# A change to a kernel

A Trainium2 kernel in raw Bass. Each change is traced through the code before it is run; then its result is given, and at the end why.

## The inputs

From the reference program:

~~~python
D_MODEL = 1024
BATCH = 1
SEQ = 256
DEPTH = 1
CHUNK = 64
CONV_CH = D_MODEL
CONV_K = 31
D_INNER = 2 * D_MODEL
HEAD_DIM = 64
N_HEADS = D_INNER // HEAD_DIM
N_GROUPS = 8
HEADS_PER_GROUP = N_HEADS // N_GROUPS
D_STATE = 128
SSM_CONV_K = 4
XBC_CH = D_INNER + 2 * N_GROUPS * D_STATE
FFN_HIDDEN = ((8 * D_MODEL // 3 + 255) // 256) * 256
RMS_EPS = 1e-6
LN_EPS = 1e-5
OFF_Z = 2 * CONV_CH
OFF_XBC = OFF_Z + D_INNER
OFF_DT = OFF_XBC + XBC_CH
OFF_GATE = OFF_DT + N_HEADS
IN_COLS = OFF_GATE + 2 * D_MODEL
LRU_HEADS = 16
LRU_HEAD_DIM = 64
D_LRU = LRU_HEADS * LRU_HEAD_DIM
SC_GROUPS = 8
SC_GROUP_DIM = 64
D_SC = SC_GROUPS * SC_GROUP_DIM
D_MIX = D_LRU + D_SC
D_IN = 2 * D_LRU + 3 * D_SC
LRU_CONV_WIDTH = 4
SC_CONV_WIDTH = 3
RG_C = 8.0
D_FF = 3 * D_MODEL
FFN_CONV_WIDTH = 3
EPS = 1e-6
_drawn_inputs = setup_inputs
def setup_inputs(seed=0):
    out = dict(first_inputs(seed))
    for name, value in second_inputs(seed + 1).items():
        if name != "x":
            out[name + "_2"] = value
    return out
def setup_inputs(seed=0):
    import zlib
    import numpy as np
    out = dict(_drawn_inputs(seed))
    spreads = {}
    factors = {'gate_b': 8.0,
     'glu_b': 4.783,
     'conv_ln_b': 5.726,
     'conv_pw_b': 3.452,
     'ssm_conv_b': 2.689,
     'norm1_g_2': 5.926,
     'lru_conv_b_2': 27.568,
     'lru_ba_2': 64.0,
     'lru_bx_2': 64.0,
     'norm2_g_2': 46.376,
     'final_g_2': 7.493}
    for name, (base, spread) in spreads.items():
        noise = np.random.default_rng([zlib.crc32(name.encode()), seed]).standard_normal(out[name].shape)
        drawn = base * np.exp(spread * noise) if base else spread * noise
        out[name] = jnp.asarray(drawn.astype(out[name].dtype))
    for name, factor in factors.items():
        out[name] = (out[name] * factor).astype(out[name].dtype)
    return out
~~~

## The kernel

This version passes the check below. Parts that the changes do not touch are left out, as marked.

~~~python
from contextlib import ExitStack
import numpy as np
import concourse.bass as bass
from concourse import mybir
F32 = mybir.dt.float32
F32R = mybir.dt.float32r
ALU = mybir.AluOpType
ACT = mybir.ActivationFunctionType
P = 128
T = 256
D = 1024
KD = D // P
TT = T // P
PIECE = 8 * P
RING = 8
LEAD = 6
PAIRS = RING // 2
CONV_K = 31
PAD = CONV_K - 1
GROUPS = 8
# ... lines 21 to 25 left out
FFN = 2816
KF = FFN // P
D_LRU = 1024
D_SC = 512
KSC = D_SC // P
LRU_K = 4
# ... lines 32 to 35 left out
RMS_EPS = 1e-6
LN_EPS = 1e-5
RG_C = 8.0
GLU0 = 0
SSM0 = GLU0 + 2 * KD
TURN0 = SSM0 + 6
EARLY = 3
LOOP0 = TURN0 + 6 + EARLY
GATES0 = LOOP0 + 8 * (GROUPS - 2)
TAIL0 = GATES0 + 2 * KD - EARLY + 2
TURN_IN, TURN_GATE = (0, 1, 3, 4, 6, 8), (2, 5, 7)
IN_AT, OUT_AT = (0, 1, 3, 4, 5, 7), (2, 6)
GATE_AT = [n for n in range(TAIL0 - GATES0) if n not in OUT_AT]
PW0 = TAIL0 + 2
MIX0 = PW0 + KD
UP1 = MIX0 + KD
DOWN1 = UP1 + 2 * KF
LRUX0 = DOWN1 + KF
SC0 = LRUX0 + KD
LRUG0 = SC0 + 3 * KSC
OUT2 = LRUG0 + KD
UP2 = OUT2 + KD + KSC
# ... lines 58 to 64 stand in the diff
PARAMS = [("mix_pre_g", KD), ("glu_b", 2 * KD), ("conv_dw_w", KD * CONV_K), ("conv_dw_b", KD),
          ("conv_ln_g", KD), ("conv_ln_b", KD), ("conv_pw_b", KD), ("ssm_conv_w", 32 * SSM_K),
# ... lines 67 to 79 left out
    last = loop + 8 * (GROUPS - 2)
# ... lines 81 to 87 left out
        turn = dict(zip(IN_AT + OUT_AT, packed[0] + packed[1]))
# ... lines 89 to 94 left out
def drained_by(g, s):
    if isinstance(g, int) and g < 2:
        return 6 + TURN_IN[s] + 1 if g else s + 1
    return g * 6 + (EARLY + s + 1)
# ... lines 99 to 106 stand in the diff
    def value(self):
        return self.n if self.turn is None else self.n + self.per * self.turn
    def up(self, instruction):
        instruction.then_inc(self.sem, 1)
        self.n += 1
        return self.value()
    def enter(self, turn, per):
        self.turn, self.per, self.start = turn, per, self.n
    def leave(self, turns):
        assert self.n - self.start == self.per, (self.n - self.start, self.per)
        self.n, self.turn = self.start + self.per * turns, None
def hybrid_kernel(nc, x_in, weights, params_in, w_dt, lru_w, consts, out):
    cs_dram = nc.dram_tensor("cs_dram", [HEADS + HPG, T], F32).ap()
    stack = ExitStack()
    with stack:
        def sb(name, shape, dt=F32, scope=stack):
            return scope.enter_context(nc.sbuf_tensor(name, shape, dt))
        def sem(name):
            return stack.enter_context(nc.semaphore(name))
        raw = sb("raw", [P, RING, PIECE])
        w_hi = sb("w_hi", [P, RING, PIECE], F32R)
        w_lo = sb("w_lo", [P, RING, PIECE], F32R)
        x = sb("x", [P, KD, T])
        h_hi = sb("h_hi", [P, KD, T], F32R)
        h_lo = sb("h_lo", [P, KD, T], F32R)
# ... lines 132 to 134 left out
        zero = sb("zero", [P, P], F32R)
        mean = sb("mean", [P, T])
        sq_sum = sb("sq_sum", [P, 2, T])
        moment = sb("moment", [P, TT])
# ... lines 139 to 144 stand in the diff
        s1 = ExitStack()
        v = sb("v", [P, KD, PAD + T], scope=s1)
# ... lines 147 to 150 left out
        sq_wide = sb("sq_wide", [P, KD, PAD + T])
# ... lines 152 to 175 left out
        s5 = ExitStack()
        ig = sb("ig", [P, KD, T], scope=s5)
# ... lines 178 to 193 stand in the diff
        rs, rs2 = mean[:, :], sq_sum[:, 1, :]
        A = [stack.enter_context(nc.psum_tensor(f"A{i}", [P, 512], F32)) for i in range(4)]
# ... lines 196 to 201 stand in the diff
            return DOWN1 + 2 * KD + (DOWN1_REST * (m | 1) + DOWN1_REST - 1) // 8 + 1
        def out2_done(m):
# ... lines 204 to 211 stand in the diff
        hi_ready, lo_ready, pieces_done = sem("hi_ready"), sem("lo_ready"), sem("pieces_done")
        constants_written = sem("constants_written")
        squares_ready, sums_ready, squares_summed = sem("squares_ready"), sem("sums_ready"), sem("squares_summed")
        mean_ready, scale_ready, rstd_ready = sem("mean_ready"), sem("scale_ready"), sem("rstd_ready")
        staged, stage_hi, operand_ready = sem("staged"), sem("stage_hi"), sem("operand_ready")
        act_steps, dve_steps, pool_steps = sem("act_steps"), sem("dve_steps"), sem("pool_steps")
        dt_raw_ready, dt_raw_used, cs_ready, tok_psum, scale_read = (
            sem("dt_raw_ready"), sem("dt_raw_used"), sem("cs_ready"), sem("tok_psum"), sem("scale_read"))
        gates_ready, rs_ready, rs2_ready, scaled = sem("gates_ready"), sem("rs_ready"), sem("rs2_ready"), sem("scaled")
# ... lines 221 to 228 left out
        conv_sum_ready, centred, conv_norm, mix_drained = (
            sem("conv_sum_ready"), sem("centred"), sem("conv_norm"), sem("mix_drained"))
        x_new, lru_w_loaded, c_ready, sp_exp = sem("x_new"), sem("lru_w_loaded"), sem("c_ready"), sem("sp_exp")
        copied, xp_ready, bd_ready, bd_drained, a_ready, m2_ready, mult_ready, gelu_ready = (
# ... lines 233 to 238 stand in the diff
        def dcol(name, c):
            return par[:, bass.ds(c + AT[name], 1)]
# ... lines 241 to 263 left out
        def _(pool):
            nc.gpsimd.memset(half[:, :], -0.5).then_inc(constants_written, 1)
            nc.gpsimd.memset(zero[:, :].bitcast(F32), 0.0).then_inc(constants_written, 1)
            nc.gpsimd.memset(v[:, :, 0:PAD], 0.0).then_inc(constants_written, 1)
            nc.gpsimd.memset(ubuf[:, :, 0:SSM_K - 1], 0.0).then_inc(constants_written, 1)
            pool.wait_ge(constants_written, 4)
# ... lines 270 to 298 stand in the diff
            mm = nc.tensor.matmul
            def tile(slot, j, hi, lo, dst, first, last, free=False):
                wh = w_hi[:, slot, j * P:(j + 1) * P]
                wl = w_lo[:, slot, j * P:(j + 1) * P]
                mm(dst, wh, lo, start=first, stop=False, skip_group_check=free)
                mm(dst, wh, hi, start=False, stop=False, skip_group_check=free)
                return mm(dst, wl, hi, start=False, stop=last, skip_group_check=free)
            def native_loaded(p, turn=0):
                pe.wait_ge(loaded[p % RING], 16 * (p // RING + 1) + 16 * turn)
# ... lines 308 to 314 left out
            def chunk_piece(p, turn, dst, hi, lo, operand=None):
                pe.wait_ge(lo_ready, split_order(p, turn))
                for k in range(KD):
                    if operand is not None:
                        pe.wait_ge(operand_ready, operand + k + 1)
                    ins = tile(p % RING, k, hi[:, k, :], lo[:, k, :], dst, k == 0, k == KD - 1)
                ins.then_inc(pieces_done, 1)
# ... lines 322 to 325 left out
            def first_two(p, operand):
                pe.wait_ge(lo_ready, split_order(p + 1))
                for k in range(KD):
                    pe.wait_ge(operand_ready, operand + k + 1)
                    for j in range(2):
# ... lines 331 to 339 stand in the diff
                        spread_scale(norm_n)
                    ins = tile((p + 2) % RING, k, h_hi[:, k, :], h_lo[:, k, :], A[2][:, 0:T], k == 0, k == KD - 1)
                ins.then_inc(pieces_done, 1)
            def summed_squares(n):
                pe.wait_ge(squares_summed, n)
                for t in range(TT):
                    ins = mm(sums[:, t:t + 1], sq_sum[:, 0, t * P:(t + 1) * P], ones[:, 0:1], start=True, stop=True)
                ins.then_inc(sums_ready, 1)
# ... lines 348 to 434 left out
            def out_piece(p, turn, g, c):
                native_loaded(p, turn)
                pe.wait_ge(scale_read, g + 2)
                for m in range(KD):
                    ins = mm(acc_out(m), raw[:, p % RING, m * P:(m + 1) * P], yn[:, c, :], start=False, stop=False,
                             skip_group_check=True)
                ins.then_inc(pieces_done, 1)
            chain = {1: cb, 2: x_transposes, 3: y_products, 4: y_sums, 5: y_scale}
            def group_turn(g, base, t):
                for s in range(6):
                    single(base + IN_AT[s], 6 + EARLY + s, t, g)
                    if s in (1, 4):
# ... lines 447 to 453 stand in the diff
                    first_chain[n](0)
            with pe.Fori(0, GROUPS - 2) as i:
# ... lines 456 to 487 left out
            def up_pair(base, j, turn, read=None, n=None):
                for half_ in range(2):
# ... lines 490 to 496 stand in the diff
                up_pair(UP1, j, 0, staged, STAGED_FFN1 + j - 1)
# ... lines 498 to 516 left out
            for n in range(DOWN1_REST * KD):
                p = DOWN1 + 2 * KD + n // 8
                m, k = n // DOWN1_REST, n % DOWN1_REST
                if n % 8 == 0:
                    pe.wait_ge(lo_ready, split_order(p))
                if m == 0:
                    pe.wait_ge(operand_ready, done1 + 2 * KD + k + 1)
                ins = tile(p % RING, n % 8, hid_hi[:, 2 * KD + k, :], hid_lo[:, 2 * KD + k, :], acc_out(m),
# ... lines 525 to 559 stand in the diff
            ops += KD
            for n in range(KSC * KD):
# ... lines 562 to 584 stand in the diff
            for j in range(2, 4):
                up_pair(UP2, j, 0, pairs_drained, KD + j - 1)
            with pe.Fori(1, UP2_TURNS) as i:
                for j in range(4):
# ... lines 589 to 595 stand in the diff
            F = nc.scalar.activation
            own = Count(act_steps)
            def split_hi(p, turn=0):
                if p >= PIECES or p in NATIVE:
                    return
                s = p % RING
                act.wait_ge(loaded[s], 16 * (p // RING + 1) + 16 * turn)
                if p >= RING:
                    act.wait_ge(pieces_done, p + 1 - RING + 8 * turn)
                F(w_hi[:, s, :], raw[:, s, :], ACT.Copy).then_inc(hi_ready, 1)
            def split_stage(n, dst, turn=0, per=0):
                act.wait_ge(staged, n + 1 + per * turn)
                F(dst, stage[:, n % 2, :], ACT.Copy).then_inc(stage_hi, 1)
# ... lines 609 to 644 left out
            def drain_input(s, o, p, turn):
                act.wait_ge(pieces_done, p + 1 + 8 * turn)
                if s < 4:
                    F(ubuf[:, s, SSM_K - 1:], ring(o), ACT.Copy).then_inc(drained, 1)
                else:
                    F(zs[:, s - 4, :], ring(o), ACT.Silu).then_inc(drained, 1)
# ... lines 651 to 667 left out
            def silu_bc(g):
                for j in (0, 1):
                    act.wait_ge(conv_ready, 4 * g + (j + 1))
                    F(gb[:, j, :], gb[:, j, :], ACT.Silu).then_inc(silu_ready, 1)
            def silu_x(g):
                for j in (2, 3):
                    act.wait_ge(conv_ready, 4 * g + (j + 1))
                    F(gb[:, j, :], gb[:, j, :], ACT.Silu).then_inc(silu_ready, 1)
# ... lines 676 to 689 left out
            act.wait_ge(scale_read, 1)
# ... lines 691 to 728 stand in the diff
                        first_taps(1)
                    if n in TURN_GATE:
# ... lines 731 to 740 stand in the diff
                group_turn(i + 1, LOOP0, i)
# ... lines 742 to 769 stand in the diff
            for h in range(2):
                F(gates[:, h * KD:(h + 1) * KD, :], gates[:, h * KD:(h + 1) * KD, :], ACT.Sigmoid).then_inc(gates_ready, 1)
            staged_n = KD
            for m in range(KD):
                split_hi(PW0 + m + LEAD)
            def copy_and_square(src, dst_copy, dst_square):
# ... lines 776 to 778 left out
                F(dst_square, src, ACT.Square).then_inc(squares_ready, 1)
            for m in range(KD):
                split_hi(MIX0 + m + LEAD)
                act.wait_ge(pieces_done, MIX0 + m + 1)
# ... lines 783 to 792 stand in the diff
                    F(h_hi[:, c, :], x[:, c, :], ACT.Identity, scale=col(gain, c)).then_inc(stage_hi, 1)
                    F(sq_wide[:, c, 0:T], x[:, c, :], ACT.Square).then_inc(squares_ready, 1)
                act.wait_ge(rstd_ready, norm_n)
# ... lines 796 to 804 left out
            with act.Fori(0, UP1_TURNS) as i:
                for j in range(4):
                    ffn_pair(UP1 + 2 * j, i, i * 4 + (staged_n + j),
                             hid_hi[:, bass.ds(i * 4 + j, 1), :].rearrange("p a t -> p (a t)"), True)
# ... lines 809 to 860 stand in the diff
                F(h_hi[:, k, :], staging(k), ACT.Copy).then_inc(stage_hi, 1)
# ... lines 862 to 898 left out
        def _(dve):
            V = nc.vector
            own = Count(dve_steps)
            def after(value):
                dve.wait_ge(dve_steps, value)
            def split_lo(p, turn=0):
                if p >= PIECES or p in NATIVE:
                    return
                s = p % RING
                dve.wait_ge(hi_ready, split_order(p, turn))
                V.tensor_tensor(w_lo[:, s, :], raw[:, s, :], w_hi[:, s, :].bitcast(F32), ALU.subtract).then_inc(lo_ready, 1)
# ... lines 910 to 918 stand in the diff
                    if dyn:
# ... lines 920 to 941 left out
            def add_parts(c):
                own.up(V.tensor_tensor(sum_of(c), part[:, 0], part[:, 1], ALU.add))
# ... lines 944 to 956 left out
            def sum_squares(src, n0):
                for c in range(KD):
                    add_square(src, n0, c)
                add_squares_up()
# ... lines 961 to 975 left out
            def log1p_first(e, t1, t2, t3, t4):
                after(own.up(V.tensor_scalar(t1, e, 2.0, None, ALU.add)))
                after(own.up(V.reciprocal(t2, t1)))
                after(own.up(V.tensor_tensor(t3, e, t2, ALU.mult)))
                own.up(V.tensor_scalar(t1, t3, 2.0, None, ALU.mult))
                after(own.up(V.tensor_tensor(t4, t3, t3, ALU.mult)))
                after(own.up(V.tensor_scalar(t2, t4, 1.0 / 15, None, ALU.mult)))
            def log1p_powers(t2, t4, ds):
                for d in ds:
                    after(own.up(V.scalar_tensor_tensor(t2, t2, 1.0 / d, t4, ALU.add, ALU.mult)))
            def log1p_last(t1, t2, dst):
                after(own.up(V.scalar_tensor_tensor(dst, t2, 1.0, t1, ALU.add, ALU.mult)))
# ... lines 988 to 1012 left out
            GLU_TAPS, LOOP_TAPS, LATE_TAPS = range(5), range(5, CONV_K - 4), range(CONV_K - 4, CONV_K)
# ... lines 1014 to 1093 left out
            def group_turn(g, los, read=None, turn=0, more=True, first=True):
                los = list(los)
                def lo(n=1):
                    for _ in range(n):
                        if los:
# ... lines 1099 to 1108 stand in the diff
                    late_taps((0, 1))
                x_by_dt(g)
# ... lines 1111 to 1132 left out
            def more_taps(c, ks):
                taps(c, ks)
            after(own.value())
            for n in range(3):
# ... lines 1137 to 1148 stand in the diff
            with dve.Fori(0, GROUPS - 2) as i:
                own.enter(i, 4 * (SSM_K - 2) + len(LOOP_TAPS) + 1 + 2 + 1)
# ... lines 1151 to 1194 left out
            def residual_scaled(sums_n, norm_n, gain, next_gain, hi_n):
# ... lines 1196 to 1198 left out
                for c in range(KD + 2):
# ... lines 1200 to 1202 left out
                    if 1 <= c <= KD:
                        after(last[c - 1])
                        V.tensor_tensor(x[:, c - 1, :], x[:, c - 1, :], m_wide[:, c - 1, :],
                                        ALU.add).then_inc(x_new, 1)
                    if c >= 2:
                        dve.wait_ge(stage_hi, hi_n + c - 1)
# ... lines 1209 to 1217 stand in the diff
                        operand_low(hi_n + k - 2, staging(k - 2), h_hi[:, k - 2, :], h_lo[:, k - 2, :])
                    if k < KD:
# ... lines 1220 to 1223 left out
            for c in range(KD):
                if c >= 2:
                    split_lo(UP1 + c - 2)
                add_square(sq_wide, 2 * KD, c)
# ... lines 1228 to 1233 stand in the diff
                dve.wait_ge(staged, pair + (STAGED_FFN1 - 1))
                V.tensor_tensor(stage2[:, b, :], A[2 * b][:, 0:T], rs, ALU.mult).then_inc(scaled, 1)
# ... lines 1236 to 1256 left out
            staged_n += KF
# ... lines 1258 to 1312 stand in the diff
                    n = own.up(V.tensor_scalar(sc_sum[:, :], prod[:, 0, 1:1 + T], col("sc_conv_w_2", k * SC_K), None,
# ... lines 1314 to 1320 left out
                    n = own.up(V.tensor_tensor(sc_sum[:, :], sc_sum[:, :], rs, ALU.mult))
# ... lines 1322 to 1362 stand in the diff
                        V.tensor_tensor(x[:, c, :], x[:, c, :], acc_out(c), ALU.add).then_inc(x_new, 1)
# ... lines 1364 to 1432 left out
    cut = [w[k * P:(k + 1) * P, m * P:(m + 1) * P] for k, m in order]
# ... lines 1434 to 1442 left out
        for base in (xbc, 2 * D):
# ... lines 1444 to 1484 left out
    def taps(w):
        return w.reshape(w.shape[0], -1, P).transpose(2, 1, 0).reshape(P, -1)
# ... lines 1487 to 1496 left out
        "lru_conv_w_2": taps(a["lru_conv_w_2"][0]), "sc_conv_w_2": taps(a["sc_conv_w_2"][0]),
# ... lines 1498 to 1506 left out
    lru = np.zeros((P, KD, 2, P), np.float32)
# ... lines 1508 to 1529 left out
~~~

## The check

Each version is built for the chip and then run in the instruction-level simulator with its race detector on. The run must end, and the outputs must be finite and agree with the reference within bounds. A version can fail by a data race, a semaphore race, a deadlock, NaN or inf, wrong values, a read of memory that it has not written, or a refusal by the build. The simulator fills memory that was never written with NaN and refuses most reads of bytes that still belong to an earlier tile. The race detector takes semaphore waits and drains, with what follows from them, as order. Queue order serves between TensorE's matmuls and transposes, except in the row-tile case below; on another engine it does not order a compute instruction's write after an earlier compute instruction's read, whatever the distance. It also counts as data races, when nothing orders them, two engines on one PSUM bank and 32-partition quadrant, reads included; two matmuls from different row tiles of one tiling mode into one bank and quadrant; and two Pool instructions in which different Q7 cores both read or both write the same 16 partitions, the cores being counted from each operand's start partition. A wait on an engine's compute instruction covers its earlier compute instructions. Most reads of SBUF or PSUM bytes last written under another tensor's name are refused, padding included.

## Change 1, to the kernel above

~~~diff
--- before.py
+++ after.py
@@ -58,7 +58,7 @@
 DOWN2 = UP2 + 2 * KF2
 PIECES = DOWN2 + KF2
 GLU_NATIVE = (0, 1, 5, 9)
-NATIVE = frozenset(GLU_NATIVE) | frozenset([LOOP0 + 8 * i + n for i in range(GROUPS - 1) for n in OUT_AT]) | frozenset(range(TAIL0, UP1))
+NATIVE = frozenset(GLU_NATIVE) | frozenset([LOOP0 + 8 * i + n for i in range(GROUPS - 1) for n in OUT_AT]) | frozenset(range(TAIL0, UP1)) | frozenset(range(OUT2, UP2))
 UP1_TURNS = 2 * KF // RING
 UP2_TURNS = 2 * KF2 // RING
 DOWN1_REST = KF - 2 * KD
@@ -99,8 +99,6 @@
 def split_order(p, turn=0):
     return sum(q not in NATIVE for q in range(p)) + 1 + (6 if p < GATES0 else 8) * turn
 STAGED_FFN1 = KD
-STAGED_SC = STAGED_FFN1 + KF
-STAGED_LRU = STAGED_SC + KSC
 class Count:
     def __init__(self, sem):
         self.sem, self.n, self.turn = sem, 0, None
@@ -139,6 +137,7 @@
         scale = sb("scale", [P, TT])
         stage = sb("stage", [P, 2, T])
         stage2 = sb("stage2", [P, 2, T])
+        sp = sb("sp", [P, 8, KD])
         ident = cst[:, 0:P]
         ones = cst[:, P:2 * P]
         mask = cst[:, 2 * P:5 * P]
@@ -178,16 +177,11 @@
         a_t = sb("a_t", [P, KD, T], scope=s5)
         th = sb("th", [P, KD, T], scope=s5)
         bd = sb("bd", [P, KD, 2, P], scope=s5)
-        sc_hi = sb("sc_hi", [P, KSC, T], F32R, s5)
-        sc_lo = sb("sc_lo", [P, KSC, T], F32R, s5)
+        sc = sb("sc", [P, KSC, T], scope=s5)
+        lru = sb("lru", [P, KD, T], scope=s5)
         sc_sum = sb("sc_sum", [P, T], scope=s5)
         u2 = sb("u2", [P, 2, LRU_K - 1 + T], scope=s5)
-        sp = sb("sp", [P, 8, KD], scope=s5)
         s5.close()
-        s6 = ExitStack()
-        lru_hi = sb("lru_hi", [P, KD, T], F32R, s6)
-        lru_lo = sb("lru_lo", [P, KD, T], F32R, s6)
-        s6.close()
         xp, rg = sq_wide, m_wide
         def staging(k):
             return (stage if k % 4 < 2 else stage2)[:, k % 2, :]
@@ -196,6 +190,7 @@
         B = stack.enter_context(nc.psum_tensor("B", [P, 4, 512], F32))
         sums = A[3][:, 0:TT]
         rstd = A[3][:, T:2 * T]
+        new_sums = B[:, 0, 0:TT]
         def acc_out(m):
             return B[:, m // 2, (m % 2) * T:(m % 2 + 1) * T]
         def down1_done(m):
@@ -204,8 +199,10 @@
             return OUT2 + KSC + (m | 1) + 1
         def splits_before(m, done, first, end):
             return range(done(m - 1) + 1 if m else first, min(done(m) + 1, end))
+        def whole_bank(n):
+            return A[n % 8][:, :] if n % 8 < 4 else B[:, n % 8 - 4, :]
         def eight_banks(n):
-            return A[n % 8][:, 0:T] if n % 8 < 4 else B[:, n % 8 - 4, 0:T]
+            return whole_bank(n)[:, 0:T]
         loaded = [sem(f"loaded{i}") for i in range(RING)]
         x_loaded = [sem("x_loaded0"), sem("x_loaded1")]
         const_loaded, wdt_loaded = sem("const_loaded"), sem("wdt_loaded")
@@ -233,6 +230,7 @@
             sem("copied"), sem("xp_ready"), sem("bd_ready"), sem("bd_drained"), sem("a_ready"), sem("m2_ready"),
             sem("mult_ready"), sem("gelu_ready"))
         sc_copied, tap_ready, conv2_ready = sem("sc_copied"), sem("tap_ready"), sem("conv2_ready")
+        lru_tap, sc_ready, lru_ready = sem("lru_tap"), sem("sc_ready"), sem("lru_ready")
         out_ready, stored = sem("out_ready"), sem("stored")
         def col(name, c, n=1):
             return par[:, AT[name] + c:AT[name] + c + n]
@@ -270,29 +268,7 @@
             def rsqrt(n):
                 pool.wait_ge(mean_ready, n)
                 nc.gpsimd.tensor_tensor(scale[:, :], moment[:, :], half[:, :], ALU.pow).then_inc(scale_ready, 1)
-            def split_lo(p, turn=0):
-                s = p % RING
-                pool.wait_ge(hi_ready, split_order(p, turn))
-                nc.gpsimd.tensor_tensor(w_lo[:, s, :], raw[:, s, :], w_hi[:, s, :].bitcast(F32),
-                                        ALU.subtract).then_inc(lo_ready, 1)
-            for n in range(1, 11):
-                rsqrt(n)
-            def sum_squares(n0):
-                for c in range(1, KD):
-                    pool.wait_ge(squares_ready, n0 + c + 1)
-                    if c > 1:
-                        pool.wait_ge(pool_steps, (n0 - 3 * KD) // (2 * KD) * (KD - 2) + c - 1)
-                    ins = nc.gpsimd.tensor_tensor(sq_sum[:, 0, :], sq_wide[:, c, 0:T],
-                                                  sq_wide[:, 0, 0:T] if c == 1 else sq_sum[:, 0, :], ALU.add)
-                    ins.then_inc(squares_summed if c == KD - 1 else pool_steps, 1)
-            for n in (11, 13):
-                rsqrt(n)
-                sum_squares((n - 8) * KD)
-                rsqrt(n + 1)
-            pool.wait_ge(lo_ready, split_order(LRUX0 + LEAD - 1))
-            for p in range(LRUX0, OUT2):
-                split_lo(p + LEAD)
-            for n in range(15, 17):
+            for n in range(1, 17):
                 rsqrt(n)
         @block.tensor
         def _(pe):
@@ -331,9 +307,25 @@
                         ins = tile((p + j) % RING, k, h_hi[:, k, :], h_lo[:, k, :], A[j][:, 0:T], k == 0, k == KD - 1)
                         if k == KD - 1:
                             ins.then_inc(pieces_done, 1)
-            def scaled_start(p, operand, summed_n, norm_n):
-                first_two(p, operand)
-                summed_squares(summed_n)
+            def sum_square(n0, k):
+                pe.wait_ge(squares_ready, n0 + k + 1)
+                for t in range(TT):
+                    ins = mm(new_sums[:, t:t + 1], sq_wide[:, k, t * P:(t + 1) * P], ones[:, 0:1], start=False,
+                             stop=k == KD - 1, skip_group_check=True)
+                if k == KD - 1:
+                    ins.then_inc(sums_ready, 1)
+            def scaled_start(p, operand, n0, norm_n):
+                pe.wait_ge(lo_ready, split_order(p + 1))
+                mm(new_sums, zero[:, :], zero[:, 0:TT], start=True, stop=False, skip_group_check=True)
+                for k in range(KD):
+                    pe.wait_ge(operand_ready, operand + k + 1)
+                    for j in range(2):
+                        ins = tile((p + j) % RING, k, h_hi[:, k, :], h_lo[:, k, :], A[j][:, 0:T], k == 0, k == KD - 1)
+                        if k == KD - 1:
+                            ins.then_inc(pieces_done, 1)
+                    if k:
+                        sum_square(n0, k - 1)
+                sum_square(n0, KD - 1)
                 pe.wait_ge(lo_ready, split_order(p + 2))
                 for k in range(KD):
                     if k == 5:
@@ -447,7 +439,7 @@
                         out_piece(base + OUT_AT[s // 4], t, g - 1, s // 4)
                     if s in chain:
                         chain[s](g)
-            first_chain = {2: cb, 4: x_transposes, 5: y_products, 7: y_sums, 8: y_scale}
+            first_chain = {1: cb, 3: x_transposes, 5: y_products, 7: y_sums, 8: y_scale}
             for n in range(6 + EARLY):
                 single(TURN0 + n, 6 + n)
                 if n in first_chain:
@@ -490,7 +482,7 @@
                     if n is not None:
                         pe.wait_ge(read, n)
                     chunk_piece(base + 2 * j + half_, turn, A[j % 2 * 2 + half_][:, 0:T], h_hi, h_lo)
-            scaled_start(UP1, KD, 4, 12)
+            scaled_start(UP1, KD, 3 * KD, 12)
             pe.wait_ge(rs_ready, 1)
             chunk_piece(UP1 + 3, 0, A[3][:, 0:T], h_hi, h_lo)
             for j in range(2, 4):
@@ -525,35 +517,31 @@
                            False, False, True)
                 if n % 8 == 7:
                     ins.then_inc(pieces_done, 1)
-            summed_squares(5)
+            summed_squares(4)
             spread_scale(13)
             ops = done1 + KF
             def block_gates(c):
                 pe.wait_ge(xp_ready, c + 1)
                 if c == 0:
                     pe.wait_ge(lru_w_loaded, 16)
-                if c >= 2:
-                    pe.wait_ge(bd_drained, c - 1)
-                mm(B[:, 2 * (c % 2), 0:T], bd[:, c, 0, :], xp[:, c, 0:T], start=True, stop=True)
-                mm(B[:, 2 * (c % 2) + 1, 0:T], bd[:, c, 1, :], xp[:, c, 0:T], start=True,
-                   stop=True).then_inc(bd_ready, 1)
-            scaled_start(LRUX0, ops, 6, 14)
+                mm(whole_bank(c)[:, 0:T], bd[:, c, 0, :], xp[:, c, 0:T], start=True, stop=True)
+                mm(whole_bank(c)[:, T:2 * T], bd[:, c, 1, :], xp[:, c, 0:T], start=True, stop=True).then_inc(bd_ready, 1)
+            scaled_start(LRUX0, ops, 5 * KD, 14)
+            pe.wait_ge(rs_ready, 2)
             for c in range(3, KD):
-                pe.wait_ge(copied, c - 2)
-                chunk_piece(LRUX0 + c, 0, A[c % 3][:, 0:T], h_hi, h_lo)
-                block_gates(c - 3)
+                chunk_piece(LRUX0 + c, 0, eight_banks(c), h_hi, h_lo)
+                if c >= 4:
+                    block_gates(c - 4)
             for n in range(3 * KSC):
-                if n < 3:
-                    pe.wait_ge(copied, KD)
-                if n == 4:
-                    pe.wait_ge(bd_drained, KD)
-                if n >= 8:
-                    pe.wait_ge(staged, STAGED_SC + (n - 8) // 3 + 1)
+                if n < 8:
+                    pe.wait_ge(bd_drained, n + 1)
+                else:
+                    pe.wait_ge(sc_ready, (n - 8) // 3 + 1)
                 chunk_piece(SC0 + n, 0, eight_banks(n), h_hi, h_lo)
-                if n < 3:
-                    block_gates(KD - 3 + n)
+                if n < 4:
+                    block_gates(4 + n)
             for c in range(KD):
-                pe.wait_ge(staged, STAGED_LRU - 1 if c < 4 else STAGED_LRU)
+                pe.wait_ge(sc_ready, (c + 4) // 3 + 1)
                 chunk_piece(LRUG0 + c, 0, eight_banks(c + 4), h_hi, h_lo)
             pe.wait_ge(gelu_ready, 4)
             clear_accumulators()
@@ -562,23 +550,23 @@
                 p = OUT2 + n // 8
                 m, k = n // KSC, n % KSC
                 if n % 8 == 0:
-                    pe.wait_ge(lo_ready, split_order(p))
+                    native_loaded(p)
                 if m == 0:
-                    pe.wait_ge(operand_ready, ops + k + 1)
-                ins = tile(p % RING, n % 8, sc_hi[:, k, :], sc_lo[:, k, :], acc_out(m), False, False, True)
+                    pe.wait_ge(sc_ready, k + 1)
+                ins = mm(acc_out(m), raw[:, p % RING, n % 8 * P:(n % 8 + 1) * P], sc[:, k, :], start=False, stop=False,
+                         skip_group_check=True)
                 if n % 8 == 7:
                     ins.then_inc(pieces_done, 1)
-            ops += KSC
             for m in range(KD):
                 p = OUT2 + KSC + m
-                pe.wait_ge(lo_ready, split_order(p))
+                native_loaded(p)
                 for k in range(KD):
                     if m == 0:
-                        pe.wait_ge(operand_ready, ops + k + 1)
-                    ins = tile(p % RING, k, lru_hi[:, k, :], lru_lo[:, k, :], acc_out(m), False, False, True)
+                        pe.wait_ge(lru_ready, k + 1)
+                    ins = mm(acc_out(m), raw[:, p % RING, k * P:(k + 1) * P], lru[:, k, :], start=False, stop=False,
+                             skip_group_check=True)
                 ins.then_inc(pieces_done, 1)
-            ops += KD
-            summed_squares(7)
+            summed_squares(5)
             spread_scale(15)
             first_two(UP2, ops)
             up_pair(UP2, 1, 0)
@@ -589,7 +577,7 @@
                     up_pair(UP2, j, i, pairs_drained, i * 4 + (KD + j - 1))
             clear_accumulators()
             down_turns(DOWN2, KF2 // 8, ops + KD)
-            summed_squares(8)
+            summed_squares(6)
             spread_scale(16)
         @block.scalar
         def _(act):
@@ -691,38 +679,35 @@
             def group_turn(g, base, t):
                 def split(n):
                     split_hi(base + n + LEAD, t)
+                split(1)
+                split(2)
                 silu_bc(g)
-                split(0)
-                split(1)
                 drain_input(0, 0, base + IN_AT[0], t)
+                split(3)
+                drain_input(1, 1, base + IN_AT[1], t)
                 silu_x(g)
-                split(2)
-                drain_input(1, 1, base + IN_AT[1], t)
                 decays(g)
-                split(3)
                 drain_input(2, 2, base + IN_AT[2], t)
-                split(4)
                 split(5)
                 drain_input(3, 3, base + IN_AT[3], t)
                 split(6)
                 y_squares(g)
                 first_taps(g + 1)
                 drain_input(4, 4, base + IN_AT[4], t)
+                split(7)
                 exponents(g + 1)
-                split(7)
                 drain_input(5, 5, base + IN_AT[5], t)
             def drain_gate(s, n, p):
                 act.wait_ge(pieces_done, p + 1)
                 F(gates[:, s, :], ring(n), ACT.Identity, bias=col("gate_b", s)).then_inc(drained, 1)
             def first_turn():
-                silu_bc(0)
                 exponents(0)
                 split_hi(TURN0 + LEAD)
+                silu_bc(0)
+                silu_x(0)
                 for n in range(6 + EARLY):
                     p = TURN0 + n
                     if n == 1:
-                        silu_x(0)
-                    if n == 2:
                         decays(0)
                     if n == 6:
                         y_squares(0)
@@ -731,10 +716,10 @@
                         drain_gate(TURN_GATE.index(n), n, p)
                     else:
                         drain_input(TURN_IN.index(n), n, p, 0)
+                    if n + 1 < 6 + EARLY:
+                        split_hi(p + 1 + LEAD)
                     if n == 6:
                         exponents(1)
-                    if n + 1 < 6 + EARLY:
-                        split_hi(p + 1 + LEAD)
             first_turn()
             with act.Fori(0, GROUPS - 2) as i:
                 own.enter(i, 3 * HPG)
@@ -742,28 +727,28 @@
                 own.leave(GROUPS - 2)
             g = GROUPS - 1
             act.wait_ge(csrow_loaded, 16 * (GROUPS + 1))
+            for n in range(3):
+                split_hi(GATES0 + n + LEAD)
             silu_bc(g)
             def conv_operand(c):
                 act.wait_ge(conv_norm, c + 1)
                 F(acc[:, c, :], acc[:, c, :], ACT.Silu, bias=col("conv_ln_b", c)).then_inc(conv_operand_ready, 1)
-            split_hi(GATES0 + LEAD)
             for n in range(2 * KD - EARLY):
                 p = GATES0 + GATE_AT[n]
-                split_hi(p + 1 + LEAD)
                 drain_gate(EARLY + n, EARLY + n, p)
-                if n == 0:
+                if n:
+                    split_hi(p + 2 + LEAD)
+                if n == 1:
                     silu_x(g)
-                if n == 1:
                     decays(g)
-                if n in (1, 4):
-                    split_hi(p + 2 + LEAD)
+                if n == 4:
+                    split_hi(p + 3 + LEAD)
                 if n == 4:
                     y_squares(g)
                 if n == 10:
                     for c in range(KD):
                         act.wait_ge(centred, c + 1)
                         F(v[:, c, 0:T], acc[:, c, :], ACT.Square).then_inc(squares_ready, 1)
-            split_hi(TAIL0 + 1 + LEAD)
             for c in range(KD):
                 conv_operand(c)
             act.wait_ge(drained, 6 * GROUPS + 2 * KD)
@@ -783,10 +768,12 @@
                 copy_and_square(A[(72 + m) % 3][:, 0:T], m_wide[:, m, :], sq_wide[:, m, 0:T])
             def residual_squares(n, first=0, end=0):
                 for c in range(KD):
-                    for p in splits_before(c, out2_done, first, end):
+                    for p in splits_before(c, out2_done, first, end - 2):
                         split_hi(p + LEAD)
                     act.wait_ge(x_new, n + c + 1)
                     F(sq_wide[:, c, 0:T], x[:, c, :], ACT.Square).then_inc(squares_ready, 1)
+                for p in range(max(end - 2, 0), end):
+                    split_hi(p + LEAD)
             def scaled_operand(n, gain, norm_n):
                 for c in range(KD):
                     act.wait_ge(x_new, n + c + 1)
@@ -809,52 +796,50 @@
             for j in range(4 * UP1_TURNS, KF):
                 ffn_pair(UP1 + 2 * j, 0, staged_n + j, hid_hi[:, j, :], False)
             staged_n += KF
+            n = own.up(F(sp[:, 0, :], col("lru_lambda_2", 0, KD), ACT.Abs))
+            act.wait_ge(act_steps, n)
+            F(sp[:, 1, :], sp[:, 0, :], ACT.Exp, scale=-1.0).then_inc(sp_exp, 1)
             for m in range(KD):
                 for p in splits_before(m, down1_done, DOWN1, LRUX0):
                     split_hi(p + LEAD)
                 act.wait_ge(pieces_done, down1_done(m))
                 copy_and_square(acc_out(m), m_wide[:, m, :], sq_wide[:, m, 0:T])
             act.dma_start(bd[:, :, :, :], lru_w).then_inc(lru_w_loaded, 16)
-            n = own.up(F(sp[:, 0, :], col("lru_lambda_2", 0, KD), ACT.Abs))
-            act.wait_ge(act_steps, n)
-            F(sp[:, 1, :], sp[:, 0, :], ACT.Exp, scale=-1.0).then_inc(sp_exp, 1)
             scaled_operand(KD, "norm1_g_2", 14)
+            def lru_first_tap(c):
+                act.wait_ge(copied, c + 1)
+                F(xp[:, c, 0:T], u2[:, c % 2, LRU_K - 1:], ACT.Identity, scale=col("lru_conv_w_2", c * LRU_K + LRU_K - 1),
+                  bias=col("lru_conv_b_2", c)).then_inc(lru_tap, 1)
             def lru_gates(c):
                 act.wait_ge(bd_ready, c + 1)
-                F(rg[:, c, :], B[:, 2 * (c % 2), 0:T], ACT.Sigmoid, bias=col("lru_ba_2", c)).then_inc(act_steps, 1)
+                F(rg[:, c, :], whole_bank(c)[:, 0:T], ACT.Sigmoid, bias=col("lru_ba_2", c)).then_inc(act_steps, 1)
                 own.n += 1
-                F(ig[:, c, :], B[:, 2 * (c % 2) + 1, 0:T], ACT.Sigmoid, bias=col("lru_bx_2", c)).then_inc(bd_drained, 1)
+                F(ig[:, c, :], whole_bank(c)[:, T:2 * T], ACT.Sigmoid, bias=col("lru_bx_2", c)).then_inc(bd_drained, 1)
             for c in range(KD):
                 split_hi(LRUX0 + c + LEAD)
-                if c >= 2:
-                    lru_gates(c - 2)
+                lru_first_tap(c)
+                if c >= 5:
+                    lru_gates(c - 5)
             for n in range(3 * KSC):
                 split_hi(SC0 + n + LEAD)
-                k, j = n // 3, n % 3
-                if j == 2:
-                    split_stage(staged_n + k, sc_hi[:, k, :])
-                if n < 2:
-                    lru_gates(KD - 2 + n)
-                if 2 <= n < 6:
+                if n < 5:
+                    lru_gates(KD - 5 + n)
+                if 5 <= n < 9:
                     act.wait_ge(c_ready, 1)
                     act.wait_ge(bd_drained, KD)
-                    for c in range(2 * n - 4, 2 * n - 2):
-                        last = own.up(F(a_t[:, c, :], rg[:, c, :], ACT.Exp, scale=sp[:, 7, c:c + 1]))
-                        F(th[:, c, :], rg[:, c, :], ACT.Tanh, scale=sp[:, 7, c:c + 1]).then_inc(act_steps, 1)
-                        own.n += 1
-                if n == 5:
+                    for c in range(2 * n - 10, 2 * n - 8):
+                        own.up(F(a_t[:, c, :], rg[:, c, :], ACT.Exp, scale=sp[:, 7, c:c + 1]))
+                        own.up(F(th[:, c, :], rg[:, c, :], ACT.Tanh, scale=sp[:, 7, c:c + 1]))
+                if n == 8:
                     act.wait_ge(act_steps, own.n)
                     F(rg[:, :, :], a_t[:, :, :], ACT.Square).then_inc(a_ready, 1)
-                if n == 7:
+                if n == 11:
                     act.wait_ge(m2_ready, 1)
                     F(th[:, :, :], th[:, :, :], ACT.Sqrt, scale=-1.0).then_inc(mult_ready, 1)
-            staged_n += KSC
             for c in range(KD):
                 split_hi(LRUG0 + c + LEAD)
                 act.wait_ge(scaled, KF + c + 1)
                 F(stage2[:, c % 2, :], stage2[:, c % 2, :], ACT.Gelu_apprx_tanh).then_inc(gelu_ready, 1)
-                split_stage(staged_n + c, lru_hi[:, c, :])
-            staged_n += KD
             residual_squares(2 * KD, OUT2, UP2)
             for k in range(KD):
                 act.wait_ge(staged, staged_n + k + 1)
@@ -910,9 +895,9 @@
             def operand_low(n, src, hi, lo):
                 dve.wait_ge(stage_hi, n + 1)
                 V.tensor_tensor(lo, src, hi.bitcast(F32), ALU.subtract).then_inc(operand_ready, 1)
-            def moment_of(n, count, eps):
+            def moment_of(n, count, eps, src=sums):
                 dve.wait_ge(sums_ready, n)
-                return V.tensor_scalar(moment[:, :], sums, 1.0 / count, eps, ALU.mult, ALU.add)
+                return V.tensor_scalar(moment[:, :], src, 1.0 / count, eps, ALU.mult, ALU.add)
             def taps(c, ks, bias=None, start=None):
                 dyn = not isinstance(c, int)
                 def vs(k):
@@ -1099,10 +1084,15 @@
                             split_lo(los.pop(0), turn)
                 if first:
                     conv_inputs(g, (0, 1))
+                    lo()
+                    conv_inputs(g, (2, 3))
                 lo()
-                conv_inputs(g, (2, 3))
                 masked_scores(g)
-                lo()
+                if not first:
+                    lo()
+                    more_taps(0, LOOP_TAPS[12:])
+                    add_parts(0)
+                    after(own.value())
                 if more:
                     taps(g + 1, LOOP_TAPS[:6], start="sum")
                 else:
@@ -1137,12 +1127,12 @@
                 split_lo(SSM0 + n + LEAD)
             dve.wait_ge(tok_psum, 1)
             V.tensor_copy(tok[:, :, :], A[3][:, 0:5 * HEADS].rearrange("p (a b) -> p a b", a=5)).then_inc(scale_read, 1)
-            taps(0, LOOP_TAPS, start="sum")
-            add_parts(0)
-            for n in range(3, 5):
+            taps(0, LOOP_TAPS[:12], start="sum")
+            conv_inputs(0, (0, 1))
+            split_lo(SSM0 + 3 + LEAD)
+            conv_inputs(0, (2, 3))
+            for n in range(4, 6):
                 split_lo(SSM0 + n + LEAD)
-            conv_inputs(0, (0, 1))
-            split_lo(SSM0 + 5 + LEAD)
             def ahead(base, count):
                 return [base + n + LEAD for n in range(count) if base + n + LEAD not in NATIVE]
             group_turn(0, ahead(TURN0, 6 + EARLY), first=False)
@@ -1209,9 +1199,11 @@
                         V.scalar_tensor_tensor(h_lo[:, c - 2, :], x[:, c - 2, :], col(next_gain, c - 2),
                                                h_hi[:, c - 2, :].bitcast(F32), ALU.mult,
                                                ALU.subtract).then_inc(operand_ready, 1)
-                moment_of(sums_n + 1, D, RMS_EPS).then_inc(mean_ready, 1)
+                moment_of(sums_n + 1, D, RMS_EPS, new_sums).then_inc(mean_ready, 1)
             def normed_operand(sums_n, norm_n, gain, hi_n):
                 moment_of(sums_n, D, RMS_EPS).then_inc(mean_ready, 1)
+                for p in range(UP2 - 2, UP2):
+                    split_lo(p + LEAD)
                 dve.wait_ge(rstd_ready, norm_n)
                 for k in range(KD + 2):
                     if k >= 2:
@@ -1228,6 +1220,16 @@
             add_squares_up()
             residual_scaled(12, 11, "mix_post_g", "ffn_pre_g", hi_n)
             hi_n += KD
+            def lru_rates():
+                dve.wait_ge(sp_exp, 1)
+                log1p_first(sp[:, 1, :], sp[:, 2, :], sp[:, 3, :], sp[:, 4, :], sp[:, 5, :])
+                log1p_powers(sp[:, 3, :], sp[:, 5, :], (13, 11, 9, 7, 5, 3))
+                log1p_last(sp[:, 2, :], sp[:, 3, :], sp[:, 6, :])
+                n = own.up(V.tensor_scalar(sp[:, 2, :], col("lru_lambda_2", 0, KD), -1.0, 0.0, ALU.mult, ALU.max))
+                after(n)
+                n = own.up(V.tensor_tensor(sp[:, 3, :], sp[:, 2, :], sp[:, 6, :], ALU.add))
+                after(n)
+                V.tensor_scalar(sp[:, 7, :], sp[:, 3, :], -RG_C, None, ALU.mult).then_inc(c_ready, 1)
             def ffn_pair(p, turn, pair, hi, lo):
                 b = (p // 2) % 2
                 dve.wait_ge(pieces_done, p + 1 + 8 * turn)
@@ -1258,55 +1260,58 @@
             for c in range(KD):
                 for p in splits_before(c, down1_done, DOWN1, LRUX0):
                     split_lo(p + LEAD)
+                if c == 0:
+                    lru_rates()
                 add_square(sq_wide, 4 * KD, c)
             add_squares_up()
             residual_scaled(14, 13, "ffn_post_g", "norm1_g_2", hi_n)
             hi_n += KD
-            dve.wait_ge(sp_exp, 1)
-            log1p_first(sp[:, 1, :], sp[:, 2, :], sp[:, 3, :], sp[:, 4, :], sp[:, 5, :])
-            log1p_powers(sp[:, 3, :], sp[:, 5, :], (13, 11, 9, 7, 5, 3))
-            log1p_last(sp[:, 2, :], sp[:, 3, :], sp[:, 6, :])
-            n = own.up(V.tensor_scalar(sp[:, 2, :], col("lru_lambda_2", 0, KD), -1.0, 0.0, ALU.mult, ALU.max))
-            after(n)
-            n = own.up(V.tensor_tensor(sp[:, 3, :], sp[:, 2, :], sp[:, 6, :], ALU.add))
-            after(n)
-            V.tensor_scalar(sp[:, 7, :], sp[:, 3, :], -RG_C, None, ALU.mult).then_inc(c_ready, 1)
-            n = own.up(V.memset(u2[:, :, 0:LRU_K - 1], 0.0))
-            after(n)
+            after(own.up(V.memset(u2[:, :, 0:LRU_K - 1], 0.0)))
             dve.wait_ge(rs_ready, 2)
-            V.tensor_tensor(rs2, rs, rs, ALU.mult).then_inc(rs2_ready, 1)
-            def lru_conv(c):
+            def lru_input(c):
                 dve.wait_ge(pieces_done, LRUX0 + c + 1)
                 if c >= 2:
                     dve.wait_ge(xp_ready, c - 1)
-                V.tensor_tensor(u2[:, c % 2, LRU_K - 1:], A[c % 3][:, 0:T], rs, ALU.mult).then_inc(copied, 1)
-                dve.wait_ge(copied, c + 1)
-                n = own.up(V.tensor_scalar(xp[:, c, 0:T], u2[:, c % 2, 0:T], col("lru_conv_w_2", c * LRU_K),
-                                           col("lru_conv_b_2", c), ALU.mult, ALU.add))
-                for k in range(1, LRU_K):
-                    after(n)
+                V.tensor_tensor(u2[:, c % 2, LRU_K - 1:], eight_banks(c), rs, ALU.mult).then_inc(copied, 1)
+            def lru_conv(c):
+                dve.wait_ge(lru_tap, c + 1)
+                for k in range(LRU_K - 1):
+                    if k:
+                        after(n)
                     ins = V.scalar_tensor_tensor(xp[:, c, 0:T], u2[:, c % 2, k:k + T], col("lru_conv_w_2", c * LRU_K + k),
                                                  xp[:, c, 0:T], ALU.mult, ALU.add)
-                    if k < LRU_K - 1:
+                    if k < LRU_K - 2:
                         n = own.up(ins)
                     else:
                         ins.then_inc(xp_ready, 1)
-            for c in range(KD):
+            lru_input(0)
+            lru_input(1)
+            lru_conv(0)
+            split_lo(LRUX0 + LEAD)
+            lru_conv(1)
+            split_lo(LRUX0 + 1 + LEAD)
+            for c in range(2, KD):
+                lru_input(c)
+                split_lo(LRUX0 + c + LEAD)
                 lru_conv(c)
+            own.up(V.tensor_tensor(rs2, rs, rs, ALU.mult))
+            after(own.value())
             prod = u2
             for n_ in range(3 * KSC):
                 k, j = n_ // 3, n_ % 3
                 if j == 0:
                     dve.wait_ge(pieces_done, SC0 + n_ + 1)
-                    dve.wait_ge(rs2_ready, 1)
                     if k >= 2:
-                        dve.wait_ge(staged, STAGED_SC + k - 1)
+                        dve.wait_ge(sc_ready, k - 1)
                     V.tensor_tensor(stage2[:, k % 2, :], eight_banks(n_), rs2, ALU.mult).then_inc(sc_copied, 1)
+                split_lo(SC0 + n_ + LEAD)
                 if j == 1:
                     dve.wait_ge(sc_copied, k + 1)
                     dve.wait_ge(pieces_done, SC0 + n_ + 1)
                     if k == 0:
                         dve.wait_ge(xp_ready, KD)
+                    else:
+                        dve.wait_ge(sc_ready, k)
                     n = own.up(V.tensor_tensor(prod[:, 0, SC_K:SC_K + T], stage2[:, k % 2, :], eight_banks(n_),
                                                ALU.mult))
                     after(n)
@@ -1322,41 +1327,37 @@
                 if j == 2:
                     dve.wait_ge(pieces_done, SC0 + n_ + 1)
                     after(n)
-                    V.tensor_tensor(stage[:, (staged_n + k) % 2, :], sc_sum[:, :], eight_banks(n_),
-                                    ALU.mult).then_inc(staged, 1)
-                    operand_low(hi_n + k, stage[:, (staged_n + k) % 2, :], sc_hi[:, k, :], sc_lo[:, k, :])
-                if n_ == 3:
+                    V.tensor_tensor(sc[:, k, :], sc_sum[:, :], eight_banks(n_), ALU.mult).then_inc(sc_ready, 1)
+                if n_ == 7:
                     dve.wait_ge(bd_drained, KD)
                     own.up(V.tensor_tensor(ig[:, :, :], ig[:, :, :], xp[:, :, 0:T], ALU.mult))
-                if n_ == 6:
+                if n_ == 10:
                     dve.wait_ge(a_ready, 1)
                     V.scalar_tensor_tensor(th[:, :, :], rg[:, :, :], 1.0, th[:, :, :], ALU.add,
                                            ALU.mult).then_inc(m2_ready, 1)
-                if n_ == 9:
-                    dve.wait_ge(mult_ready, 1)
-                    inputs_scaled = own.up(V.tensor_tensor(ig[:, :, :], ig[:, :, :], th[:, :, :], ALU.mult))
-            after(inputs_scaled)
-            for c in range(KD):
-                lru_scanned = own.up(V.tensor_tensor_scan(xp[:, c, 0:T], a_t[:, c, :], ig[:, c, :], 0.0, ALU.mult,
-                                                          ALU.add))
-            hi_n += KSC
-            staged_n += KSC
-            after(lru_scanned)
+            dve.wait_ge(sc_ready, KSC)
+            def lru_output(c):
+                dve.wait_ge(gelu_ready, c + 1)
+                V.tensor_tensor(lru[:, c, :], xp[:, c, 0:T], stage2[:, c % 2, :], ALU.mult).then_inc(lru_ready, 1)
             for c in range(KD):
                 dve.wait_ge(pieces_done, LRUG0 + c + 1)
                 if c >= 2:
-                    dve.wait_ge(staged, STAGED_LRU + c - 1)
+                    dve.wait_ge(lru_ready, c - 1)
                 V.tensor_tensor(stage2[:, c % 2, :], eight_banks(c + 4), rs, ALU.mult).then_inc(scaled, 1)
-                dve.wait_ge(gelu_ready, c + 1)
-                V.tensor_tensor(stage[:, (staged_n + c) % 2, :], xp[:, c, 0:T], stage2[:, c % 2, :],
-                                ALU.mult).then_inc(staged, 1)
-                operand_low(hi_n + c, stage[:, (staged_n + c) % 2, :], lru_hi[:, c, :], lru_lo[:, c, :])
-            hi_n += KD
-            staged_n += KD
-            dve.wait_ge(lo_ready, split_order(OUT2 + LEAD - 1))
+                split_lo(LRUG0 + c + LEAD)
+                if c == 0:
+                    dve.wait_ge(mult_ready, 1)
+                    after(own.value())
+                    after(own.up(V.tensor_tensor(ig[:, :, :], ig[:, :, :], th[:, :, :], ALU.mult)))
+                n = own.up(V.tensor_tensor_scan(xp[:, c, 0:T], a_t[:, c, :], ig[:, c, :], 0.0, ALU.mult, ALU.add))
+                if c:
+                    after(n - 1)
+                    lru_output(c - 1)
+            after(n)
+            lru_output(KD - 1)
             def add_accumulated(done, n0, first=0, end=0):
                 for m in range(0, KD, 2):
-                    for p in splits_before(m, done, first, end):
+                    for p in splits_before(m, done, first, end - 2):
                         split_lo(p + LEAD)
                     dve.wait_ge(pieces_done, done(m))
                     for c in (m, m + 1):
~~~

### Trace

1. The diff, in order:
- NATIVE gains OUT2..UP2-1. STAGED_SC and STAGED_LRU go.
- `sp` moves to the main scope. `sc` and `lru` (F32) replace the hi/lo pairs.
- `new_sums` is B bank 0, columns 0:2. `whole_bank` is added.
- Semaphores `lru_tap`, `sc_ready`, `lru_ready` are added.
- Pool loses `split_lo` and `sum_squares`.
- PE: `sum_square` and a new `scaled_start`; cb and x_transposes move to n = 1, 3; block gates use eight banks; OUT2 is native.
- ACT: split order changes in the loop turn, first turn and gates phase; `sp` work moves earlier; first LRU tap; gate and exp timing.
- DVE: `moment_of(src)`, lo/conv order, tap division, `lru_rates`, LRU and SC loops, the last two UP2 splits.

2. Piece numbers. GLU0=0, SSM0=16, TURN0=22, LOOP0=31, GATES0=31+48=79, TAIL0=79+16-3+2=94. OUT_AT=(2,6) for i=0..6 makes natives 33, 37, ..., 81, 85. Then 94..UP1-1 are native. So 82, 83, 84, 86..93 are split pieces, 89 among them.

3. Does `new_sums` collide with acc_out readers? Before the zero matmul at LRUX0, PE runs `summed_squares(4)`, which needs all DOWN1 squares, so ACT has read B. DVE reads `new_sums` after `sums_ready`. PE writes B0 again at c=4, past `rs_ready` 2, which descends from that moment. Counts: n0=3*KD, then 5*KD; `squares_summed` now reaches 4, 5, 6 without Pool. Closed.

4. `xp` is sq_wide. `lru_first_tap(c)` writes it after `copied`, which follows `rs_ready` 2, hence PE's last `sum_square`. DVE taps wait `lru_tap`. u2 is rewritten after `xp_ready` c-1. Closed.

5. Eight banks. block_gates(0) enters A[0] after `xp_ready` 1, past DVE's read of A[0]. SC n=0 waits `bd_drained` 1; n=7 waits 8; n=8 reuses A[0] at `sc_ready` 1; n=11 reuses A[3] at 2. LRUG c=0 takes B0, last read in k=1, and waits 2; c=7 takes A[3], read in k=3, and waits 8/3... the index is (7+4)//3+1=4, which matches k=3. Both start=True matmuls of one bank accumulate nothing. Closed.

6. LRU tail: ACT's exps cover c=0..7 at n=5..8; DVE waits `a_ready` at n_=10 and ACT waits `m2_ready` at n=11 after its own split, so neither blocks the other. lru_output(c-1) follows after(n-1). The removed hi_n, staged_n and ops additions agree on all three engines. `sp` is 256 bytes with its own storage, written by ACT before DVE reads at `sp_exp`. Closed.

7. Native OUT2 uses F32 raw with F32 sc/lru, and waits `native_loaded`. How the loader frees native slots is left out and is not guessed at. UP2+4 and UP2+5 are split after the loops on both engines.

8. The loop turn drops split(0) and split(4). base+6 and base+10 are native (33+8i, 37+8i), so both were no-ops. Splits 1, 2, 3, 5, 6, 7 remain, six per turn, matching `split_order`. split(2) needs `pieces_done` base+1, which PE's first single gives before cb. The last loop turn has base 71 and ends with split_hi(84). In the first turn silu_x(0) needs conv_inputs(0,(2,3)), which DVE issues after splitting piece 25, whose hi part is already due. Closed.

9. Gates phase: are the nonnative pieces 86..93 each split by ACT? GATE_AT = 0,1,3,4,5,7,8,9,...,14.
- Old: split_hi(85), then p+7: 86, 87, with p+8=88 at n=1; n=2 (p=82) 89; n=3 90; n=4 (p=84) 91 and 92; n=5 (p=86) 93.
- New: `for n in range(3)` gives 85 (no-op), 86, 87. `if n: split_hi(p + 2 + LEAD)`: n=1 (p=80) gives 88; n=2 (p=82) gives 90; n=3 (p=83) gives 91; n=4 (p=84) gives 92, and p+3 gives 93; n=5 (p=86) gives 94, native.
Piece 89 is never split. p jumps from 80 to 82 over native 81, and no extra call covers the gap.

10. Is 89 native? 89=GATES0+10; the comprehension stops at i=6, whose members are 81 and 85, and TAIL0 is 94. It is not. `split_order(89)` still counts it, so DVE, whose `ahead` filter drops only NATIVE, waits for the count that 89 should give. ACT's increment for 90 satisfies it.

11. What does DVE's split_lo(89) read? Slot 1: `raw[:, s, :]` and `w_hi[:, s, :]`. The wait on `loaded[1]` for piece 89 belonged to ACT's missing split_hi(89). ACT's split of 90 waits `loaded[2]` and `pieces_done` 83. Neither is a wait on `loaded[1]` for the DMA of piece 89 into slot 1. The Trainium skill's DMA page says that completion is not FIFO per issuing engine and that only the full semaphore count shows the data landed. The read is likely unordered on every schedule.

12. Further on, every hi count is one short. DVE's split_lo(93) waits an increment that next comes from UP1's first split, in ACT's later MIX loop. That lies beyond gate drains that need PE piece 93, which needs this lo part. A hang follows, but later: split_lo(89) executes first.

13. Ranking: the read of raw slot 1 against its DMA write comes first and, if unordered, holds on every timing. The stall at 93 is certain but behind it, and the stale high part could show in the values only if the run ended. The forecast is a data race, with deadlock the nearest alternative.

Verdict before the run: it fails with a data race (chance of passing: 3 in 100).

### Result

The version deadlocked.

~~~text
DeadlockException: Deadlock detected!
simulate(): machine quiescent with 39 timeline(s) still parked — deadlock:
  core 0 I-2068: parked on SemWait { wait: SyncWait { sync_type: semaphore, id: 158, ant_name: Some("conv_sum_ready"), wait_mode: sem_ge_imm, wait_value: Some(1), wait_reg: None }, receive_overhead_ns: 29 }
  core 0 I-252: parked on SemWait { wait: SyncWait { sync_type: semaphore, id: 113, ant_name: Some("lo_ready"), wait_mode: sem_ge_imm, wait_value: Some(76), wait_reg: None }, receive_overhead_ns: 0 }
  core 0 I-5652: parked on SemWait { wait: SyncWait { sync_type: semaphore, id: 114, ant_name: Some("pieces_done"), wait_mode: sem_ge_imm, wait_value: Some(92), wait_reg: None }, receive_overhead_ns: 8 }
[cut]
~~~

## Trying a fix

Steps 9 and 12 found it. Piece 89's missing high part leaves `hi_ready` at 75, so `split_lo(93)`, needing `split_order(93)` = 76, stalls and `lo_ready` 76 never comes. The waits on `conv_sum_ready` 1 and `pieces_done` 92 likely stand behind it. Split 89 between 88 and 90.

~~~diff
--- before.py
+++ after.py
@@ -742,5 +742,5 @@
                     silu_x(g)
                     decays(g)
-                if n == 4:
+                if n in (1, 4):
                     split_hi(p + 3 + LEAD)
                 if n == 4:
~~~

At n = 1, p is 80, so 88 is followed by 89, then 90 to 93 come as before: each split piece once, in order, and `hi_ready` reaches 76. The new wait is `pieces_done` 82, for native piece 81, after `silu_x` and `decays`; its tensor code is left out, but the loop issues the like piece before its chain step. The main risk is a fault in the later, never reached second half. Chance of passing: 83 in 100.

The patched version passed the check.

The run confirms that the patched version finishes with outputs within bounds; it was not run on a chip. It does not confirm the tries' order for the other parked waits, which rests on left-out lines and was marked "likely". The patch cures the fault: it restores the missing split of piece 89. The try named `pieces_done` 82 as the new wait, but `split_hi(89)` also brings a wait for 192 on `loaded[1]`, which stands before it. It gives up no part of the change. Splitting 89 at `n == 2`, just before 90, would make the count whole too, but whether it is early enough rests on left-out lines.

## Why change 1 failed

A skipped index in `GATE_AT` needs an extra split call, because `split_order` counts every piece outside `NATIVE`, whether or not ACT splits it. Before the change, `p + 1 + LEAD` before each drain, with `p + 2 + LEAD` at `n` = 1 and 4, covered both gaps. The change moved the calls one piece ahead and kept an extra call only at `n == 4`. A chip would hang too (not run): by the code's arithmetic the next increment of `hi_ready` stands behind gate drains that need piece 93, so none can come to meet the wait.

The trace in hindsight. Steps 9, 10 and 12 found the missing piece and the stall at piece 93. The error is in step 13, which put "the read of raw slot 1" ahead of the deadlock. It took that read as unordered, as step 11 had. The message shows only the deadlock.

Step 11 also went further than its evidence with "unordered on every schedule". The printed lines show that `split_lo(89)` waits for `hi_ready` 72, which the split of 90 meets after `loaded[2]`. What the printed code did settle was a total one short of its wait, with the next split behind that wait. That certainty deserved the first rank. In the patched version `split_hi(89)` again waits on `loaded[s]` before its increment.

To carry over. When prefetch calls are re-timed in a loop over an index list with gaps, list every piece the calls produce and compare it with the set the semaphore count assumes. If the total falls short of a later wait with no increment able to follow, rank the hang above a race that is inferred from the same missing call and that the printed lines do not settle.
